# A change to a kernel

A Trainium2 kernel in raw Bass. Each change is traced through the code before it is run; then its result is given, and at the end why.

## The inputs

From the reference program:

~~~python
D_MODEL = 1024
BATCH = 1
SEQ = 512
DEPTH = 1
CHUNK = 64
MEM_LEN = 256
EPS = 1e-6
NEG = -1e30
FOX_HEAD_DIM = 64
D_FOX = 3 * D_MODEL // 4
FOX_HEADS = D_FOX // FOX_HEAD_DIM
Q_BLOCK = 128
D_S5 = 3 * D_MODEL // 4
S5_GROUP = 16
S5_GROUPS = D_S5 // S5_GROUP
S5_STATE = 64
D_MEM = D_MODEL // 2
MEM_HEADS = 4
MEM_HEAD_DIM = D_MEM // MEM_HEADS
N_BRANCH = 3
IN_SIZES = (D_FOX, D_FOX, D_FOX, FOX_HEADS, D_FOX,
            D_S5, D_S5,
            D_MEM, D_MEM,
            N_BRANCH * D_MODEL)
N_IN = sum(IN_SIZES)
DEPTH_2 = 2
HEAD_DIM = 64
A_Q_HEADS = 8
A_KV_HEADS = 2
B_GROUPS = ((128, 1), (512, 4), (2048, 16))
B_HEADS = 4
N_B = len(B_GROUPS)
D_FF = 4 * D_MODEL
GRID_W = 64
ROPE_THETA = 10000.0
A_Q_W = A_Q_HEADS * HEAD_DIM
A_KV_W = A_KV_HEADS * HEAD_DIM
B_W = B_HEADS * HEAD_DIM
IN_SIZES_2 = [A_Q_W, A_KV_W, A_KV_W] + [B_W] * (3 * N_B) + [D_MODEL, D_MODEL]
IN_W = sum(IN_SIZES_2)
IN_SPLITS = [int(v) for v in np.cumsum(IN_SIZES_2)[:-1]]
def setup_inputs(seed=0):
    out = dict(first_inputs(seed))
    for name, value in second_inputs(seed + 1).items():
        if name != "x":
            out[name + "_2"] = value
    return out
def setup_inputs(seed=0):
    import zlib
    import numpy as np
    out = dict(_drawn_inputs(seed))
    spreads = {}
    factors = {'g_norm': 8.0,
     'g_mem_norm': 8.0,
     'g_final': 2.84,
     'b_merge': 8.0,
     'lam_re': 64.0,
     'lam_im': 64.0,
     'log_step': 64.0,
     's5_b_re': 64.0,
     's5_b_im': 64.0,
     's5_c_re': 64.0,
     's5_c_im': 64.0,
     'b_glu': 8.0,
     'g_mix_2': 5.105,
     'q_norm_a_2': 8.0,
     'k_norm_a_2': 8.0,
     'q_norm_b_2': 8.0,
     'k_norm_b_2': 8.0}
    for name, (base, spread) in spreads.items():
        noise = np.random.default_rng([zlib.crc32(name.encode()), seed]).standard_normal(out[name].shape)
        drawn = base * np.exp(spread * noise) if base else spread * noise
        out[name] = __import__('jax').numpy.asarray(drawn.astype(out[name].dtype))
    for name, factor in factors.items():
        out[name] = (out[name] * factor).astype(out[name].dtype)
    return out
~~~

## The kernel

This version passes the check below. Parts that the changes do not touch are left out, as marked.

~~~python
import math
import numpy as np
import concourse.bass as bass
from concourse import mybir
F32 = mybir.dt.float32
F32R = mybir.dt.float32r
I32 = mybir.dt.int32
ALU = mybir.AluOpType
ACT = mybir.ActivationFunctionType
AX_X = mybir.AxisListType.X
P = 128
SEQ = 512
TT = SEQ // P
# ... lines 14 to 17 left out
SLOTS = 3
# ... lines 19 to 26 left out
PARTS = G5 // G6
# ... lines 28 to 30 left out
LAYERS = 2
# ... lines 32 to 44 left out
        self.sem = sem
# ... lines 46 to 48 left out
        self.K = K
# ... lines 50 to 72 left out
class Kit:
# ... lines 74 to 80 left out
        self.last = {}
        self.seen = {e: {} for e in ("sync", "tensor", "vector", "scalar")}
        self.rms_count = 0
        self.pool_turns = {}
        self.sync_turns = {}
        self.landings = {}
        self.deep = set()
        self.position = {}
        self.half_at = {}
    def sig(self, name):
        if name not in self.signals:
            self.signals[name] = Signal(self.nc.alloc_semaphore(name))
        return self.signals[name]
    def link(self, engine, name, ins):
        s = self.sig(name)
        s.total += 1
        ins.then_inc(s.sem, 1)
        engine.wait_ge(s.sem, s.total)
    def stage(self, entry=None, tensor_entry=None):
        return Stage(self, dict(self.last if entry is None else entry), tensor_entry)
    def close(self, **last):
        for engine, signal in last.items():
            self.last[engine] = (signal.sem, signal.total)
    def slot(self, i):
        kt, w = self.slabs[i][1], self.slabs[i][2]
        return self.ring[:, i % SLOTS, 0:kt * w].rearrange("p (k n) -> p k n", k=kt)
    def half(self, i, c):
        if i in self.deep:
            return [r.rearrange("p k n -> p (k n)").rearrange("p (k n) -> p k n", k=KD // 2)[:, 2 * c:2 * c + 2, :]
                    for r in self.whole(i)]
        b = self.position[(i, c)] % HALVES
        return [r[:, b // 2, 0:self.slabs[i][1], b % 2 * P:(b % 2 + 1) * P] for r in (self.ring_hi, self.ring_lo)]
    def whole(self, i):
        j = self.half_of[i] // 2
        kt = KD if i in self.deep else self.slabs[i][1]
        return [r[:, j % 2, 0:kt, :] for r in (self.ring_hi, self.ring_lo)]
    def next_slab(self, i):
        i += 1
        while i in self.ada_slab:
            i += 1
        return i
    def slab_here(self, engine, i):
        engine.wait_ge(self.sig(f"slab_landed{i % SLOTS}").sem, 16 * self.landings[i])
    def third_split(self, i):
        split = [j for j in range(i, len(self.slabs)) if self.slabs[j][3]]
        return self.half_of[split[2]]
    def turn_before(self, half, f):
        self.pool_turns.setdefault(half, []).append(f)
    def weight_here(self, engine, key):
        if key[1] is None:
            self.slab_here(engine, key[0])
        else:
            engine.wait_ge(self.sig("half_split").sem, self.position[(key[0], min(key[1], 1))] + 1)
    def weight_used(self, key, sem, value):
        if key[1] is None:
            self.done[key[0]] = (sem, value)
        else:
            for c in (0, 1) if key[1] == 2 else (key[1],):
                self.half_done[self.position[(key[0], c)]] = (sem, value)
def load_weights(K, sp):
    for i, (src, _, _, _) in enumerate(K.slabs):
        for turn in K.sync_turns.get(i, ()):
            turn(sp)
        if i >= SLOTS:
            j = i - SLOTS
            if K.slabs[j][3]:
                sp.wait_ge(K.sig("half_split").sem, K.position[(j, 1)] + 1)
# ... lines 148 to 154 stand in the diff
                rows = slice(s * HD, (s + 1) * HD) if s < 2 else slice(0, P)
                blocks = slice(0, 4) if s < 2 else slice(4, 6)
                sp.dma_start(K.slot(i)[rows, blocks, :], part).then_inc(landed, 16)
def split_weights(K, pool):
    nc = K.nc
    hi_done, lo_done = K.sig("half_high"), K.sig("half_split")
    for j in range(len(K.half_at)):
# ... lines 162 to 168 stand in the diff
        if j >= HALVES:
            pool.wait_ge(*K.half_done[j - HALVES])
            if c == 0 and (i in K.deep) != (K.half_at[j - HALVES][0] in K.deep):
                pool.wait_ge(*K.half_done[j - HALVES + 1])
        nc.gpsimd.tensor_scalar(hi, raw, 1.0, 1.0, ALU.mult, ALU.mult).then_inc(hi_done.sem, 1)
        pool.wait_ge(hi_done.sem, j + 1)
        nc.gpsimd.tensor_tensor(lo, raw, hi.bitcast(F32), ALU.subtract).then_inc(lo_done.sem, 1)
def plan_slabs(K, T):
    halves = 0
    landed = [0] * SLOTS
    K.first = {}
    def add(name, w, rows, col0, cols, split=True, part=None, pairs=False, width=SLAB_W, below=None):
        nonlocal halves
        for c in range(0, cols, width):
            if part is not None and c // width != part:
                continue
            n = min(width, cols - c)
            cols_of = w[rows[0]:rows[1], col0 + c:col0 + c + n]
            if pairs:
                half = (rows[1] - rows[0]) // 2
                ap = [cols_of[s * half:(s + 1) * half].rearrange("(k d) n -> d k n", d=HD) for s in range(2)]
            else:
                ap = [cols_of.rearrange("(k p) n -> p k n", p=P)]
            deep = (rows[1] - rows[0]) // P
            if below is not None:
                ap.append(below[0][0:below[1], col0 + c:col0 + c + n].rearrange("(k p) n -> p k n", p=P))
                deep += below[1] // P
            slot = len(K.slabs) % SLOTS
            landed[slot] += len(ap)
            K.landings[len(K.slabs)] = landed[slot]
            K.first.setdefault(name, len(K.slabs))
            if split:
                K.half_of[len(K.slabs)] = halves
                K.position[(len(K.slabs), 0)], K.position[(len(K.slabs), 1)] = halves, halves + 1
                halves += 2
                if width == SEQ:
                    K.deep.add(len(K.slabs))
            K.slabs.append((ap, deep, n, split))
    K.ada_after = {}
    K.ada_order = []
    K.ada_slab = {}
    n_ada = [0, 0]
    def ada(l):
        i = n_ada[l]
        if i == 24:
            return
        n_ada[l] += 1
        last = len(K.slabs) - 1
        key = (last, 1) if K.slabs[last][3] else (last, None)
        K.ada_after[key] = len(K.slabs)
        K.ada_slab[len(K.slabs)] = (l, i)
        K.ada_order.append((l, i))
        K.done[len(K.slabs)] = (K.sig("ada_scaled").sem, l * 24 + i + 1)
        add(f"ada{l}{i}", T["w_ada_2"][l], (0, D), 0, 6 * D, False, part=i)
    w = T["w_in"][0]
    dm = (0, D)
    add("u", w, dm, O_U, 768)
    add("gs", w, dm, O_GS, 768)
    add("q", w, dm, O_Q, 768)
    add("k", w, dm, O_K, 768)
    add("f", w, dm, O_F, SLAB_W)
    add("v", w, dm, O_V, 768)
    for i in range(3):
        add(f"glu_z{i}", T["w_glu"][0], (0, 768), 0, 768, False, part=i)
        if i != 1:
            ada(0)
    add("gf", w, dm, O_GF, 768)
    add("qm", w, dm, O_QM, 512)
    for i in range(2):
        add("mk", T["w_mem_kv"][0], dm, 0, 512, False, part=i)
        ada(0)
    for i in range(2):
        add("mv", T["w_mem_kv"][0], dm, 512, 512, False, part=i)
        if i < 1:
            ada(0)
    add("gm", w, dm, O_GM, 512)
    for mp in range(4):
        for b, (pw, rows) in enumerate((("w_proj_fox", 768), ("w_proj_s5", 768), ("w_proj_mem", 512))):
            add(f"merge{mp}{b}g", w, dm, O_GL + D * b, D, part=mp)
            add(f"merge{mp}{b}p", T[pw][0], (0, rows), 0, D, part=mp)
            one, other = (len(K.slabs) - 2, 1), (len(K.slabs) - 1, 0)
            K.position[one], K.position[other] = K.position[other], K.position[one]
            if (mp, b) != (3, 2):
# ... lines 252 to 258 stand in the diff
        for g in range(6):
            for s in range(2):
                add(f"qkv{l}", w2, (512 * s, 512 * s + 512), 0, 3072, part=g, width=SEQ)
        for mp in range(4):
            add(f"m{l}{mp}ga", w2, dm, 3072, D, part=mp)
            add(f"m{l}{mp}gb", w2, dm, 4096, D, part=mp)
        for mp in range(4):
# ... lines 266 to 272 stand in the diff
                if what == 1:
                    add(f"ff1{l}{kg}{c}", T["w_ff1_2"][l], dm, 0, FF, part=4 * kg + c)
                else:
                    add(f"ff2{l}{kg}{c}", T["w_ff2_2"][l], (D * kg, D * kg + D), 0, D, part=c)
                if l == 0 and (kg, c) != (0, 0) and (what, kg, c) != (1, 0, 1) and n_ada[1] < 20:
                    ada(0 if n_ada[0] < 24 else 1)
                if l == 1 and what == 1 and (kg, c) in ((0, 2), (0, 3), (1, 0), (1, 1)):
                    ada(1)
    K.half_at = {h: key for key, h in K.position.items()}
    if n_ada != [24, 24] or K.ada_order != sorted(K.ada_order):
        raise ValueError(f"slabs of ada: {n_ada}")
def ada_scale(K, e, slab):
    l, i = K.ada_slab[slab]
    n = l * 24 + i
    w = K.slot(slab)
    K.slab_here(e, slab)
    for k in range(KD):
        ins = K.nc.scalar.activation(w[:, k, :], w[:, k, :], ACT.Copy, scale=K.c_act[:, k:k + 1])
    ins.then_inc(K.sig("ada_products").sem, 1)
def ada_add(K, e, slab):
    l, i = K.ada_slab[slab]
    n = l * 24 + i
    e.wait_ge(K.sig("ada_products").sem, n + 1)
    if n >= 2:
        e.wait_ge(K.sig("ada_summed").sem, n - 1)
    K.nc.vector.tensor_reduce(K.ada_acc[:, n % 2, :], K.slot(slab).rearrange("p k n -> p n k"), AX_X, ALU.add
                              ).then_inc(K.sig("ada_scaled").sem, 1)
def ada_sum(K, pe, slab, bank):
    l, i = K.ada_slab[slab]
    n = l * 24 + i
    pe.wait_ge(K.sig("ada_scaled").sem, n + 1)
    if n >= 1:
        pe.wait_ge(K.sig("ada_taken").sem, n)
    for c in range(2):
        ins = K.nc.tensor.matmul(K.ps[:, bank, 2 * (n % 2) + c:2 * (n % 2) + c + 1], K.ada_acc[:, n % 2, c * P:(c + 1) * P],
                                 K.ones[:, 0:1], start=True, stop=True)
    ins.then_inc(K.sig("ada_summed").sem, 1)
def ada_take(K, e, slab, bank):
    l, i = K.ada_slab[slab]
    n = l * 24 + i
    e.wait_ge(K.sig("ada_summed").sem, n + 1)
    K.nc.vector.tensor_tensor(K.ada[:, l, 2 * i:2 * i + 2], K.ps[:, bank, 2 * (n % 2):2 * (n % 2) + 2],
                              K.b_ada[l][:, 2 * i:2 * i + 2], ALU.add).then_inc(K.sig("ada_taken").sem, 1)
def tiles_stage(K, tiles, banks, act=None, dve=None, act_on=None, after=None, entry=None, arriving=None, tensor_entry=None, act_lead=4,
                also=None, ahead=None, ada_bank=7, late=None, entry_at=None, waits=None, ada_lead=2, ada_lag=3):
    nc, ps = K.nc, K.ps
    made, taken, between = (K.sig(s) for s in ("tile_made", "tile_taken", "act_to_dve"))
    m0, t0, b0 = made.total, taken.total, between.total
    after = after or {}
    N = len(tiles)
    final = {}
    for n, t in enumerate(tiles):
        for m in t:
            if m[5] is not None:
                final[m[5]] = n
                K.weight_used(m[5], made.sem, m0 + n + 1)
    ada = {}
    for key, n in final.items():
        if key in K.ada_after:
            ada.setdefault(max(n - ada_lead, 0), []).append(K.ada_after[key])
    for slabs in ada.values():
        slabs.sort()
    if ada and dve is None:
        raise ValueError("ada's slabs belong to stages in which VectorE takes the tiles")
    rest = [s for n in range(N - ada_lag, N) for s in ada.get(n, [])]
    if late is not None:
        late += rest
    bufs = (ada_bank if ada else 8) // banks
    both = act is not None and dve is not None
    on = [n for n in range(N) if act_on is None or act_on(n)]
# ... lines 343 to 346 left out
    with K.stage(entry, arriving[2] if arriving else tensor_entry) as block:
        @block.tensor
        def _(pe):
# ... lines 350 to 372 left out
            for n, t in enumerate(tiles):
# ... lines 374 to 387 left out
                for s in ada.get(n - ada_lag, []):
# ... lines 389 to 392 left out
        if act is None and (ada or also is not None):
            @block.scalar
            def _(e):
                for n in range(N):
                    for s in ada.get(n, []):
# ... lines 398 to 400 left out
        if act is not None:
            @block.scalar
            def _(e):
                j = 0
                for n in range(N):
# ... lines 406 to 411 left out
                    for s in ada.get(n, []):
                        ada_scale(K, e, s)
        if dve is not None:
            @block.vector
            def _(e):
                for n in range(N):
# ... lines 418 to 423 left out
                    for s in ada.get(n - ada_lag, []):
                        ada_take(K, e, s, ada_bank)
                    for s in ada.get(n, []):
# ... lines 427 to 434 left out
        K.close(scalar=between)
    n_ada = sum(len(x) for x in ada.values())
    K.sig("ada_taken").total += n_ada
    K.close(tensor=made, vector=taken)
    if n_ada:
        K.close(ada=K.sig("ada_taken"))
class Stream:
    def __init__(self, K, tiles, banks, take, arriving=None, also=None):
        self.K, self.tiles, self.banks, self.take_one = K, tiles, banks, take
# ... lines 444 to 455 left out
        K = self.K
# ... lines 457 to 476 left out
    def take(self, e, upto):
        while (self.took + 1) * self.size <= upto:
            n = self.took
            e.wait_ge(self.made.sem, self.m0 + n + 1)
            self.take_one(e, n, self.K.ps[:, self.banks[n], :]).then_inc(self.taken.sem, 1)
            self.took += 1
            if self.also is not None:
                self.also(e, n)
def products(bank, rows, cols, pairs, key):
    return [(bank, rows, cols, a, b, key, i == 0, i == len(pairs) - 1) for i, (a, b) in enumerate(pairs)]
def column_tiles(K, slab0, n_tiles, kt, rhs, n=SEQ, bank=0):
    out = []
    for m in range(n_tiles):
# ... lines 490 to 499 left out
        else:
            w = K.slot(s)
# ... lines 502 to 521 left out
def norm_stage(K, src, gain, dst, shift, sums, last, twice=None, banks=(7, 6, 1)):
# ... lines 523 to 540 left out
    with K.stage(tensor_entry={}) as block:
# ... lines 542 to 610 left out
        def _(e):
# ... lines 612 to 621 left out
            for k in range(KD):
                if k >= 2:
                    e.wait_ge(low.sem, l0 + k - 1)
                v.scalar_tensor_tensor(tmp[:, k % 2, :], src[:, k, :], gain[:, k:k + 1],
# ... lines 626 to 629 left out
            if twice is not None:
                e.wait_ge(copied.sem, c0 + 1)
                for k in range(KD):
                    ins = v.scalar_tensor_tensor(twice[2][:, k, :], src[:, k, :], twice[1][:, k:k + 1], outer_rstd[:, :],
# ... lines 634 to 644 left out
    K.close(tensor=spread)
    before = dict(K.last)
    K.close(scalar=high, vector=low)
    if twice is not None:
        outer.total += 1
        K.close(vector=outer)
    return low, l0, before, 1
def attention_stage(K, steps, probs, turned, first_slab, stream=None, paces=None):
# ... lines 653 to 655 left out
    S, M, X, I, Q, T, C, V, N = (K.sig(s) for s in names)
# ... lines 657 to 705 left out
    with K.stage() as block:
        @block.tensor
        def _(pe):
# ... lines 709 to 711 left out
            for i in range(U + LAG + 1):
# ... lines 713 to 752 left out
                if 0 <= j < U:
# ... lines 754 to 758 left out
                    elif j >= O_BUFS:
# ... lines 760 to 769 left out
        def _(e):
            for i in range(U + LAG + 1):
                if stream is not None:
                    stream.take(e, paces[i])
# ... lines 774 to 784 left out
                if stream is not None:
                    stream.take(e, paces[i + 1] if GROUPS == 1 else (paces[i] + paces[i + 1]) // 2)
# ... lines 787 to 801 left out
                if stream is not None and i == U + LAG:
                    stream.take(e, paces[-1])
# ... lines 804 to 852 left out
    K.close(tensor=V, scalar=C, vector=N)
def wide_attention_stage(K, steps, probs, turned, stream, paces):
# ... lines 855 to 857 left out
    S, M, X, I, Q, T, C, V, N = (K.sig(s) for s in names)
# ... lines 859 to 863 left out
    with K.stage() as block:
# ... lines 865 to 904 left out
        def _(e):
            for i in range(U + 1):
# ... lines 907 to 922 left out
                stream.take(e, paces[i][0])
            stream.take(e, paces[U][2])
# ... lines 925 to 954 left out
    K.close(tensor=V, scalar=C, vector=N)
# ... lines 956 to 982 left out
def s5_stages(K, T, arriving):
# ... lines 984 to 1021 left out
    pad = R("pad", [H5, G6, P + 112], 73728)
# ... lines 1023 to 1038 left out
    K.fox = dict(qA=qA, kA=kA, vS=vS, forget=forget, causal=causal, memn=memn, here=here, load_forget=load_forget)
# ... lines 1040 to 1062 left out
    U_N, GS_N, Q_N, K_N, F_N, V_N = 0, 6, 12, 18, 24, 25
# ... lines 1064 to 1070 left out
    def take(e, n, ps):
        if n < GS_N:
            return nc.scalar.activation(uP[:, n, :].rearrange("p (s c) -> p s c", s=CH),
                                        ps.rearrange("p (c s) -> p s c", s=CH), ACT.Copy)
        if n < Q_N:
            if n == GS_N:
                e.wait_ge(xa.sem, 16)
            return nc.scalar.activation(K.gate[:, n - GS_N, :], ps, ACT.Copy)
        if n == F_N:
            return nc.scalar.activation(flog, ps[0:FOX_H, :], ACT.Identity, bias=K.b_forget[:, 0:1])
        slot = slot_of(n)
        if n < F_N:
            if aways[slot]:
                e.wait_ge(away[slot].sem, 16 * aways[slot])
            return nc.scalar.activation(staged[:, slot, :], ps, ACT.Copy, scale=FOX_D ** -0.5 if n < K_N else 1.0)
        t = (n - V_N) % TT
        if t == 0:
            for x in (slot, slot + 1):
                e.wait_ge(away[x].sem, 16 * aways[x])
        rows = staged[:, slot:slot + 2, :].rearrange("p a n -> p (a n)")
        return nc.scalar.activation(rows[:, t * SLAB_W:(t + 1) * SLAB_W], ps[:, 0:SLAB_W], ACT.Copy)
    def also(e, n):
# ... lines 1093 to 1095 left out
        if Q_N <= n < F_N:
            slot = slot_of(n)
            dst, m = (sq, n - Q_N) if n < K_N else (sk, n - K_N)
            e.wait_ge(stream.taken.sem, stream.t0 + n + 1)
            e.dma_start(dst[m * P:(m + 1) * P, :], staged[:, slot, :]).then_inc(away[slot].sem, 16)
            aways[slot] += 1
        if n >= V_N and (n - V_N) % TT == TT - 1:
            slot, i = slot_of(n), (n - V_N) // TT
            e.wait_ge(stream.taken.sem, stream.t0 + n + 1)
            e.dma_start(sv[:, :, i * SLAB_W:(i + 1) * SLAB_W],
                        staged[:, slot:slot + 2, :].rearrange("p a n -> p (a n)").rearrange("p (t n) -> p t n", t=TT)
                        ).then_inc(away[slot].sem, 16)
            aways[slot] += 1
    stream = Stream(K, tiles, [6 + n % 2 for n in range(len(tiles))], take, arriving, also)
    END = 24 * len(tiles)
    START, W_MADE = 264, 300
    turn_at = [(START if n == 0 else W_MADE + 66 * (n - 1) + 24) for n in range(PARTS)]
    pad_at = [(W_MADE if n == 0 else W_MADE + 66 * (n - 1) + 54) for n in range(PARTS)]
    out_at = [W_MADE + 66 * (n + 1) for n in range(4)] + [660, 720]
# ... lines 1115 to 1146 left out
    def next_turn(sp, n):
        sp.wait_ge(y_made.sem, n + 1)
        if n + 2 < PARTS:
# ... lines 1150 to 1163 left out
    for n in range(PARTS):
        K.sync_turns.setdefault(min(slab_at(out_at[n]) + 3, K.first["glu_z0"]), []).append(lambda sp, n=n: next_turn(sp, n))
    K.sync_turns.setdefault(K.first["glu_z0"], []).append(lambda sp: load_y(sp, PARTS - 1))
    K.sync_turns.setdefault(K.first["glu_z2"] + 1, []).append(spread_forget)
    before = dict(K.last)
    part = lambda n: slice(n * G6, (n + 1) * G6)
    shape2 = [P, G6, NC5]
    with K.stage(before, arriving[2]) as block:
        @block.tensor
        def _(pe):
# ... lines 1174 to 1199 left out
                stream.feed(pe, pad_at[n])
                pe.wait_ge(w_made.sem, n + 1)
                if n >= 1:
                    pe.wait_ge(pad_copied.sem, n)
                for g in range(G6):
                    ins = nc.tensor.matmul(ps[0:H5, g // 4, (g % 4) * P:(g % 4 + 1) * P], bb1[:, n * G6 + g, :],
                                           W[n % 2][:, g, 0:CH, :], start=True, stop=True)
                ins.then_inc(pad_made.sem, 1)
            turn_part(0)
            pad_part(0)
            for n in range(PARTS):
                pe.wait_ge(bkT_copied.sem, n + 1)
                pe.wait_ge(u_back[n % 2].sem, 16 * CH * (n // 2 + 1))
                if n >= 1:
                    pe.wait_ge(scan_made.sem, n)
                for g in range(G6):
                    ins = nc.tensor.matmul(ps[:, 4, g * NC5:(g + 1) * NC5], BkT[:, g, :], U[n % 2][:, g, :],
                                           start=True, stop=True)
                ins.then_inc(drive_made.sem, 1)
                if n + 1 < PARTS:
                    turn_part(n + 1)
                    pad_part(n + 1)
                stream.feed(pe, out_at[n])
                pe.wait_ge(state_made.sem, n + 1)
                pe.wait_ge(laid.sem, 16 * CH * (n + 1))
                if n >= 1:
                    pe.wait_ge(y_copied.sem, n)
                for g in range(G6):
                    out = ps[:, 5, g * NC5:(g + 1) * NC5]
                    nc.tensor.matmul(out, TT5[:, g, :], U[n % 2][:, g, :], start=True, stop=False)
                    ins = nc.tensor.matmul(out, W[n % 2][:, g, 1:CH + 1, :], H[:, g, :], start=False, stop=True)
                ins.then_inc(y_made.sem, 1)
            stream.feed(pe, END)
        @block.scalar
        def _(e):
            e.dma_start(K.scratch_x.rearrange("(t p) n -> p t n", p=P), K.xT[:, :, :]).then_inc(xa.sem, 16)
            stream.take(e, 144)
            e.wait_ge(ready.sem, 3)
            nc.scalar.activation(tB[:, :, :], tE[:, :, :], ACT.Sin, scale=-TURN).then_inc(acted.sem, 1)
            nc.scalar.activation(tC[:, :, :], tE[:, :, :], ACT.Sin, scale=0.5 * TURN).then_inc(acted.sem, 1)
            stream.take(e, START - 24)
            def copy_turned(n):
                e.wait_ge(bk_turned.sem, n + 1)
                if n >= 1:
                    e.wait_ge(drive_made.sem, n)
                nc.scalar.activation(BkT[:, :, :], ps[:, 2:4, :].rearrange("p b n -> p (b n)").rearrange(
                    "p (g n) -> p g n", g=G6), ACT.Copy).then_inc(bkT_copied.sem, 1)
                stream.take(e, turn_at[n])
            def make_sines(n):
                e.wait_ge(angles.sem, n + 1)
                nc.scalar.activation(sinj[n % 2], cosj[n % 2][:, :, :], ACT.Sin, scale=TURN).then_inc(sines.sem, 1)
                nc.scalar.activation(half[:, :, :], cosj[n % 2][:, :, :], ACT.Sin, scale=0.5 * TURN
                                     ).then_inc(sines.sem, 1)
                e.wait_ge(sines.sem, 2 * n + 2)
                K.link(e, "act_step", nc.scalar.activation(half[:, :, :], half[:, :, :], ACT.Square, scale=2.0 ** 0.5))
                nc.scalar.activation(cosj[n % 2][:, :, :], half[:, :, :], ACT.Copy, bias=1.0, scale=-1.0
                                     ).then_inc(cosines.sem, 1)
            def lay_toeplitz(n):
                e.wait_ge(pad_made.sem, n + 1)
                if n >= 1:
                    e.wait_ge(laid.sem, 16 * CH * n)
                nc.scalar.activation(pad[:, :, 112:240], ps[0:H5, 0:2, :].rearrange("p b n -> p (b n)").rearrange(
                    "p (g n) -> p g n", g=G6), ACT.Copy).then_inc(pad_copied.sem, 1)
                stream.take(e, pad_at[n])
                e.wait_ge(pad_copied.sem, n + 1)
                if n >= 1:
# ... lines 1266 to 1273 stand in the diff
            copy_turned(0)
            make_sines(0)
            for n in range(PARTS):
                e.wait_ge(drive_made.sem, n + 1)
                if n >= 1:
                    e.wait_ge(state_made.sem, n)
                swapped(ps[:, 4, :].rearrange("p (g c) -> p g c", g=G6), drive_swapped)
                lay_toeplitz(n)
                if n + 1 < PARTS:
                    copy_turned(n + 1)
                    make_sines(n + 1)
                e.wait_ge(scan_made.sem, n + 1)
                swapped(Gs[:, :, :], scan_swapped)
                stream.take(e, pad_at[n + 1] if n + 1 < PARTS else out_at[n] - 24)
                e.wait_ge(y_made.sem, n + 1)
                if n >= 1:
                    e.wait_ge(y_out[(n - 1) % 2].sem, 16 * CH * ((n - 1) // 2 + 1))
                nc.scalar.activation(Y[:, :, :], ps[:, 5, :].rearrange("p (g c) -> p g c", g=G6), ACT.Copy
                                     ).then_inc(y_copied.sem, 1)
                stream.take(e, out_at[n])
            def gelu_of(t):
                e.wait_ge(d_done.sem, t + 1)
                nc.scalar.activation(yP[:, t, :], yP[:, t, :], ACT.Gelu_apprx_tanh).then_inc(gelu.sem, 1)
            for x in away:
                e.wait_ge(x.sem, 16 * 3)
            e.dma_start(qA[:, :, :], sq.rearrange("(t p) n -> p t n", p=P)).then_inc(qb.sem, 16)
            e.dma_start(kA[:, :, :], sk.rearrange("(t p) n -> p t n", p=P)).then_inc(qb.sem, 16)
            e.dma_start(memn[:, :, :], T["mem"][0].rearrange("(t p) d -> p t d", p=P)).then_inc(K.sig("mem_loaded").sem, 16)
            rest = END - out_at[-1]
            stream.take(e, END - rest * 3 // 4)
            step = lambda i: K.link(e, "act_step", i)
            step(nc.scalar.activation(fw[:, 2, :], flog, ACT.Abs))
            step(nc.scalar.activation(fw[:, 2, :], fw[:, 2, :], ACT.Exp, scale=-1.0))
            nc.scalar.activation(fw[:, 2, :], fw[:, 2, :], ACT.Ln, bias=K.one[0:FOX_H, 0:1]).then_inc(ln.sem, 1)
            stream.take(e, END - rest // 2)
            gelu_of(0)
            gelu_of(1)
            stream.take(e, END - rest // 4)
            gelu_of(2)
            gelu_of(3)
            stream.take(e, END)
            gelu_of(4)
            gelu_of(5)
            for x in away:
                e.wait_ge(x.sem, 16 * aways[away.index(x)])
            e.dma_start(vS[:, :, :], sv).then_inc(qb.sem, 16)
        @block.vector
        def _(e):
            step = lambda ins: K.link(e, "dve_step", ins)
            e.wait_ge(loaded.sem, 16 * 9)
            v.tensor_scalar(lamn[:, 2, :], K.ones[0:G5, :], lscol[:, 0:1], None, ALU.mult).then_inc(spread.sem, 1)
            e.wait_ge(turned.sem, 1)
            step(v.tensor_copy(lam[:, :, :], K.ps[:, 0, 0:3 * G5].rearrange("p (i g) -> p i g", i=3)))
            e.wait_ge(turned.sem, 2)
            flat = C1[:, :, :].rearrange("p g h -> p (g h)")
            cps = K.ps[:, 1:3, :].rearrange("p b n -> p (b n)")
            v.tensor_copy(flat[0:P5], cps[0:P5, 0:G5 * H5])
            v.tensor_scalar(flat[P5:P], cps[P5:P, 0:G5 * H5], -1.0, None, ALU.mult).then_inc(ready.sem, 1)
            e.wait_ge(turned.sem, 3)
            v.tensor_scalar(B2[:, 0:24, :], K.ps[:, 3, 0:384].rearrange("p (g h) -> p g h", h=H5), -1.0, None,
                            ALU.mult)
            step(v.tensor_scalar(B2[:, 24:48, :], K.ps[:, 4, 0:384].rearrange("p (g h) -> p g h", h=H5), -1.0, None,
                                 ALU.mult))
            one = lambda a: a[:, 0, :]
            exact_exp(K, e, lam[:, 2, :], lam[:, 2, :], one(tA), one(tB), one(tC))
            step(v.tensor_tensor(one(tD), lam[:, 0, :], lam[:, 2, :], ALU.mult))
# ... lines 1340 to 1347 left out
            step(v.memset(tD[:, 0, :], 1.0))
            times = lambda n: tD[:, n, :].unsqueeze(1).broadcast_to([P, n, G5])
            for n in (1, 2, 4):
                step(v.tensor_tensor(tD[:, n + 1:2 * n + 1, :], tD[:, 1:n + 1, :], times(n), ALU.mult))
            step(v.tensor_copy(mag8[:, :], tD[:, CH, :]))
            step(v.tensor_tensor(tE[:, :, :], angle8[:, :].unsqueeze(1).broadcast_to([P, CH + 1, G5]), kk, ALU.mult))
            to_whole_turns(K, e, tE[:, :, :], tA[:, :, :]).then_inc(ready.sem, 1)
            e.wait_ge(ready.sem, 3)
            step(v.tensor_copy(angle8[:, :], tE[:, CH, :]))
            e.wait_ge(acted.sem, 2)
            step(v.tensor_tensor(tC[:, :, :], tC[:, :, :], tC[:, :, :], ALU.mult))
            step(v.tensor_scalar(tC[:, :, :], tC[:, :, :], -2.0, 1.0, ALU.mult, ALU.add))
            step(v.tensor_tensor(pow_re[:, :, :], tC[:, :, :], tD[:, :, :], ALU.mult))
            step(v.tensor_tensor(pow_im[:, :, :], tB[:, :, :], tD[:, :, :], ALU.mult))
            nr, den, q = tA[:, 0, :], tA[:, 1, :], tA[:, 2, :]
            lr, li = lam[:, 0, :], lam[:, 1, :]
            step(v.tensor_scalar(nr, pow_re[:, 1, :], 1.0, None, ALU.subtract))
            step(v.tensor_tensor(den, lr, lr, ALU.mult))
            step(v.tensor_tensor(q, li, li, ALU.mult))
            step(v.tensor_tensor(den, den, q, ALU.add))
            step(v.reciprocal(den, den))
            step(v.tensor_tensor(f_re[:, :], nr, lr, ALU.mult))
            step(v.tensor_tensor(q, pow_im[:, 1, :], li, ALU.mult))
            step(v.tensor_tensor(f_re[:, :], f_re[:, :], q, ALU.add))
            step(v.tensor_tensor(f_re[:, :], f_re[:, :], den, ALU.mult))
            step(v.tensor_tensor(f_im[:, :], pow_im[:, 1, :], lr, ALU.mult))
            step(v.tensor_tensor(q, nr, li, ALU.mult))
            step(v.tensor_tensor(f_im[:, :], f_im[:, :], q, ALU.subtract))
            step(v.tensor_tensor(f_im[:, :], f_im[:, :], den, ALU.mult))
            def input_table(g):
                fr, fi = (x[:, g].unsqueeze(2).broadcast_to([P, g.stop - g.start, H5]) for x in (f_re, f_im))
                x1, x2 = X3[:, 0, g], X3[:, 1, g]
                v.tensor_tensor(x1, B2[:, g], fi, ALU.mult)
                step(v.tensor_tensor(x2, B1[:, g], fi, ALU.mult))
                v.tensor_tensor(B1[:, g], B1[:, g], fr, ALU.mult)
                step(v.tensor_tensor(B2[:, g], B2[:, g], fr, ALU.mult))
                v.tensor_tensor(B1[:, g], B1[:, g], x1, ALU.add)
                return v.tensor_tensor(B2[:, g], B2[:, g], x2, ALU.subtract)
            step(input_table(part(0)))
            def combine(out, re, im, m1, m2, n, count):
                shape = [P, G6, count, H5]
                x = t1[:, :, 0:count, :]
                fr = re[:, 0:count, part(n)].rearrange("p k g -> p g k")
                fi = im[:, 0:count, part(n)].rearrange("p k g -> p g k")
                step(v.tensor_tensor(out, fr.unsqueeze(3).broadcast_to(shape),
                                     m1[:, part(n), :].unsqueeze(2).broadcast_to(shape), ALU.mult))
                step(v.tensor_tensor(x, fi.unsqueeze(3).broadcast_to(shape),
                                     m2[:, part(n), :].unsqueeze(2).broadcast_to(shape), ALU.mult))
                return v.tensor_tensor(out, out, x, ALU.add)
            def drive_table(n):
                if n >= 1:
                    e.wait_ge(bk_turned.sem, n)
                combine(Bk[:, :, :, :], pow_re, pow_im, bb1, bb2, n, CH).then_inc(bk_made.sem, 1)
            def angle_table(n):
                x = cosj[n % 2][:, :, :]
                step(v.tensor_tensor(x, angle8[:, part(n)].unsqueeze(2).broadcast_to(shape2),
                                     K.counts[:, 0:NC5].unsqueeze(1).broadcast_to(shape2), ALU.mult))
                to_whole_turns(K, e, x, tmp[:, :, :]).then_inc(angles.sem, 1)
            def out_table(n):
                if n >= 2:
                    e.wait_ge(y_made.sem, n - 1)
                combine(W[n % 2][:, :, :, :], pow_re, pow_im, C1, C2, n, CH + 1).then_inc(w_made.sem, 1)
                if n == 0:
                    v.memset(rho[:, :, 0:1], 0.0)
                step(v.tensor_copy(rho[:, :, 1:NC5], mag8[:, part(n)].unsqueeze(2).broadcast_to([P, G6, NC5 - 1])))
            def add_skip(n):
                e.wait_ge(y_back[n % 2].sem, 32 * (n // 2 + 1))
# ... lines 1415 to 1424 stand in the diff
                co, si = cosj[n % 2][:, :, :], sinj[n % 2]
                drive = ps[:, 4, :].rearrange("p (g c) -> p g c", g=G6)
                if n + 1 < PARTS:
                    drive_table(n + 1)
                if n + 1 < PARTS:
                    angle_table(n + 1)
                e.wait_ge(angles.sem, min(n + 2, PARTS))
                e.wait_ge(drive_swapped.sem, n + 1)
                e.wait_ge(cosines.sem, n + 1)
                step(v.tensor_tensor(tmp[:, :, :], X[:, :, :], si, ALU.mult))
                step(v.tensor_tensor(X[:, :, :], drive, co, ALU.mult))
                step(v.tensor_tensor(tmp[:, :, :], tmp[:, :, :], X[:, :, :], ALU.add))
                flat = lambda x: x[:, :, :].rearrange("p g c -> p (g c)")
                v.tensor_tensor_scan(flat(Gs), flat(rho), flat(tmp), 0.0, ALU.mult, ALU.add).then_inc(scan_made.sem, 1)
                if n + 1 < PARTS:
                    e.wait_ge(scan_made.sem, n + 1)
                    out_table(n + 1)
                e.wait_ge(scan_made.sem, n + 1)
                step(v.tensor_tensor(co, Gs[:, :, :], co, ALU.mult))
                e.wait_ge(scan_swapped.sem, n + 1)
                step(v.tensor_tensor(tmp[:, :, :], X[:, :, :], si, ALU.mult))
                if n >= 1:
                    e.wait_ge(y_made.sem, n)
                v.memset(H[:, :, 0:1], 0.0)
                v.tensor_tensor(H[:, :, 1:NC5], co[:, :, 0:NC5 - 1], tmp[:, :, 0:NC5 - 1], ALU.subtract
                                ).then_inc(state_made.sem, 1)
                if n >= 2:
                    add_skip(n - 2)
            add_skip(PARTS - 2)
            e.wait_ge(y_made.sem, PARTS)
            step(v.tensor_scalar(fw[:, 1, :], flog, 0.0, None, ALU.min))
            e.wait_ge(ln.sem, 1)
            step(v.tensor_tensor(fw[:, 1, :], fw[:, 1, :], fw[:, 2, :], ALU.subtract))
            step(v.memset(fw[:, 3, :], 1.0))
            step(v.tensor_tensor_scan(fw[:, 0, :], fw[:, 3, :], fw[:, 1, :], 0.0, ALU.mult, ALU.add))
            v.tensor_scalar(fw[:, 4, :], fw[:, 0, :], -1.0, None, ALU.mult).then_inc(sm.sem, 1)
            add_skip(PARTS - 1)
    K.sig("pad_cleared").total += 1
    loaded.total += 16 * 9
    turned.total += 4
    ready.total += 4
    acted.total += 2
    for g in (bk_made, w_made, angles, scan_made, state_made, d_done, bk_turned, pad_made, drive_made, y_made, bkT_copied,
              pad_copied, drive_swapped, scan_swapped, y_copied):
        g.total += PARTS
    sines.total += 2 * PARTS
    laid.total += 16 * CH * PARTS
    us.total += 16
    xa.total += 16
    for n in range(4):
        away[n].total += 16 * aways[n]
    for g in (ln, sm):
        g.total += 1
    fr.total += 32
    qb.total += 48
    K.sig("mem_loaded").total += 16
    gelu.total += 6
    K.close(vector=d_done, tensor=stream.made, scalar=gelu)
    arriving = (gelu, 0, {}, 1)
    tiles = []
    for i in range(3):
        tiles += column_tiles(K, K.first[f"glu_z{i}"], 2, 6, yP)
    th = [R("glu_tmp", [P, SEQ], 83968)[:, :], K.xT[:, 7, :]]
    gated = K.y_s5
    def glu_act(e, n, ps):
        nc.scalar.activation(gated[:, n, :], K.gate[:, n, :], ACT.Tanh, scale=0.5)
        return nc.scalar.activation(th[n % 2], ps[:, 0, :], ACT.Tanh, bias=K.half_b_glu[:, n:n + 1], scale=0.5)
# ... lines 1492 to 1498 left out
    tiles_stage(K, tiles, 1, act=glu_act, dve=glu_dve, arriving=arriving, act_lead=2, late=late, ada_lead=0)
# ... lines 1500 to 1522 left out
    K.g_norm, K.g_mem_norm, K.g_final = col("g_norm", 8), col("g_mem_norm", 8), col("g_final", 8)
    K.s5_d = col("s5_d", 6)
    K.g_mix = [col("g_mix_2", 8, 8 * l) for l in range(LAYERS)]
    K.g_mlp = [col("g_mlp_2", 8, 8 * l) for l in range(LAYERS)]
    K.c_col = col("c_2", 8)
    K.b_ada = [K.cols[:, 1, 48 * l:48 * l + 48] for l in range(LAYERS)]
# ... lines 1529 to 1628 left out
    K.close(loads=ld, tensor=spread, xdve=by_dve, xact=by_act, cols=cols)
    arriving = (low, 0, dict(K.last), 1)
    K.close(scalar=high, vector=low)
# ... lines 1632 to 1642 left out
    K.close(vector=ha, scalar=si)
    return arriving
def fox_stages(K, T, late):
# ... lines 1646 to 1650 left out
    K.ident_half = ident_half[:, :]
    K.qm = [K.xT[:, 6, :], K.xT[:, 7, :]] + [R(f"qm{i}", [P, SEQ], 36864 + 2048 * i)[:, :] for i in range(2)]
    K.memT = R("memT", [P, KD, MEM], 40960)
    squares = R("mem_squares", [P, D], 45056)
    nar = K.narrow
    def take(e, n, x):
        if n < 6:
            return nc.scalar.activation(K.xT[:, n, :], x, ACT.Copy)
        return nc.scalar.activation(K.qm[n - 6], x, ACT.Copy, scale=MEM_D ** -0.5)
    tiles = column_tiles(K, K.first["gf"], 6, KD, K.hT) + column_tiles(K, K.first["qm"], 4, KD, K.hT)
    stream = Stream(K, tiles, [(6, 5, 7)[n % 3] for n in range(10)], take)
# ... lines 1662 to 1665 left out
    before = {name: x for name, x in K.last.items() if name != "ada"}
    with K.stage(before, {}) as block:
# ... lines 1668 to 1685 left out
        def _(e):
# ... lines 1687 to 1696 left out
            stream.take(e, 24)
# ... lines 1698 to 1701 left out
            stream.take(e, 72)
# ... lines 1703 to 1721 left out
    K.close(tensor=turned, scalar=scaled, vector=copied, store=stored, loads=K.sig("fox_loaded"))
# ... lines 1723 to 1749 left out
    K.close(stream=stream.taken)
# ... lines 1751 to 1754 left out
def mem_stages(K, T):
# ... lines 1756 to 1767 left out
    for i in range(2):
        s = K.first["mv"] + 2 * i
        w = K.slot(s)
# ... lines 1771 to 1787 left out
    tiles_stage(K, tiles, 1, dve=dve, also=also, ada_bank=6, late=last, ada_lag=5)
# ... lines 1789 to 1792 left out
    stream = Stream(K, column_tiles(K, K.first["gm"], 4, KD, K.hT), [(7, 6, 5)[n % 3] for n in range(4)],
                    lambda e, n, x: nc.scalar.activation(gm[:, n, :], x, ACT.Copy))
# ... lines 1795 to 1819 left out
    K.close(stream=stream.taken)
    before = dict(K.last)
# ... lines 1822 to 1835 left out
    K.close(vector=gated, scalar=tanh)
# ... lines 1837 to 1863 left out
def merge_tiles(K, branches, n_pairs, names):
    tiles = []
    for mp in range(n_pairs):
        for b, (highs, lows, _, _) in enumerate(branches):
            g, p = names(mp, b)
# ... lines 1869 to 1875 left out
def merge_stage(K, branches, names, bias, merged, tmp, parts, tensor_entry):
# ... lines 1877 to 1879 left out
    def place(n):
        mp, b, j = n // (2 * nb), n // 2 % nb, n % 2
        return 2 * mp + j, b
# ... lines 1883 to 1902 left out
    tiles_stage(K, merge_tiles(K, branches, 4, names), 2, act=act, dve=dve, tensor_entry={}, entry_at=(2, tensor_entry),
                waits=waits)
# ... lines 1905 to 1911 left out
def block_one(K, T, arriving):
    nc, R = K.nc, K.region
    v = nc.vector
    K.y_s5 = R("y_s5", [P, 6, SEQ], 87552)
    K.y_fox = R("y_fox", [P, 6, SEQ], 75264)
    K.y_mem = R("y_mem", [P, 4, SEQ], 67072)
    late = s5_stages(K, T, arriving)
    fox_stages(K, T, late)
    before, branches = mem_stages(K, T)
# ... lines 1921 to 1924 left out
    merge_stage(K, branches,
                lambda mp, b: (K.first[f"merge{mp}{b}g"], K.first[f"merge{mp}{b}p"]), K.half_b_merge, merged, tmp, split, before)
    K.close(x_back=K.sig("x_back"))
# ... lines 1928 to 1961 left out
    K.outer = (xq, (squared, summed), sums, [[square[:, n % 2, x, :] for n in (KD - 2, KD - 1)] for x in range(2)])
QK = {0: 0, 1: 0, 2: 1, 3: 2, 4: 3, 6: 4, 7: 5, 9: 6, 10: 7}
def qkv_stage(K, l, rope, gn, arriving):
# ... lines 1965 to 1976 left out
    before = dict(K.last)
# ... lines 1978 to 2001 left out
    with K.stage(before, arriving[2]) as block:
# ... lines 2003 to 2029 left out
        def _(e):
            for i in range(12):
# ... lines 2032 to 2045 left out
                elif i == 2:
# ... lines 2047 to 2092 left out
    K.tok, K.pairs, K.av, K.bv = tok, pairs, av, bv
    K.close(tensor=MA, scalar=VT, vector=DO)
def turn_stage(K, turn, stream, paces):
# ... lines 2096 to 2102 left out
    with K.stage(entry, tensor_entry={}) as block:
        @block.tensor
        def _(pe):
# ... lines 2106 to 2110 left out
            for n, (src, _, after) in enumerate(turn):
# ... lines 2112 to 2117 left out
                for b, x in enumerate(src):
# ... lines 2119 to 2122 left out
        def _(e):
            e.wait_ge(K.sig("x_spilled").sem, K.sig("x_spilled").total)
            stream.take(e, paces[0])
            for n in range(len(turn)):
# ... lines 2127 to 2129 left out
                stream.take(e, paces[n + 1])
# ... lines 2131 to 2139 left out
    K.close(tensor=made, scalar=acted, vector=taken)
def rope_loads(K, T, l):
    rl = K.sig("rope_loaded")
    rope, gn = K.region(f"rope{l}", [P, 4, TT, HD], 78848), K.region(f"gn{l}", [P, 8, HD], 76800)
    K.rope = rope, gn
    with K.stage() as block:
        @block.scalar
        def _(e):
            e.dma_start(rope[:, :, :, :], T["const_rope"].rearrange("p (a t d) -> p a t d", a=4, t=TT)
                        ).then_inc(rl.sem, 16)
            src = [T["q_norm_a_2"][l:l + 1, :], T["k_norm_a_2"][l:l + 1, :]]
            for gi in range(3):
                src += [T["q_norm_b_2"][l, gi:gi + 1, :], T["k_norm_b_2"][l, gi:gi + 1, :]]
            for i, a in enumerate(src):
                e.dma_start(gn[:, i, :], a.broadcast_to([P, HD])).then_inc(rl.sem, 16)
def mix_gains(K, e, l):
    v, gains, ada, ga = K.nc.vector, K.gains, K.ada[:, l, :], K.sig("gains_ready")
    e.wait_ge(K.sig("ada_taken").sem, 24 * l + 12)
    K.link(e, "gains_ready", v.scalar_tensor_tensor(gains[:, 0, :], ada[:, 8:16], 1.0, K.g_mix[l], ALU.add, ALU.mult))
    x = v.tensor_scalar(gains[:, 2, :], ada[:, 16:24], 0.5, None, ALU.mult)
# ... lines 2160 to 2163 left out
def layer(K, T, l):
# ... lines 2165 to 2167 left out
    ada = K.ada[:, l, :]
    ga = K.sig("gains_ready")
    rope, gn = K.rope
    K.close(gains=ga)
    if l == 0:
        xq, squared, sums, last = K.outer
        arriving = norm_stage(K, xq, gains[:, 3, :], K.hT, ada[:, 0:8], sums[1], last[1],
                              (squared, K.g_final, K.xT, sums[0], last[0]), banks=(2, 3, None))
    else:
        arriving = norm_stage(K, K.xT, gains[:, 0, :], K.hT, ada[:, 0:8], K.sums, K.square_last, banks=(0, 1, 6))
# ... lines 2178 to 2194 left out
    for mp in range(4):
        for b in "ab":
            tiles += column_tiles(K, K.first[f"m{l}{mp}g{b}"], 2, KD, K.hT)
    stream = Stream(K, tiles, [(6, 5, 7)[(n + 1) % 3] if n < 10 else 7 - n % 2 for n in range(16)],
                    lambda e, n, ps: nc.scalar.activation(gates[n], ps, ACT.Tanh, scale=0.5))
# ... lines 2200 to 2235 left out
    K.close(loads=ml)
# ... lines 2237 to 2293 left out
    K.close(stream=stream.taken)
# ... lines 2295 to 2322 left out
    before = dict(K.last)
    tiles_stage(K, tiles, 2, dve=mix_dve, also=mix_high, waits={(0, 0): (al.sem, al0 + 4), (0, 12): (yl.sem, yl0 + 2)})
# ... lines 2325 to 2331 left out
    K.close(x_back=xb, vector=xl, scalar=xh)
    def residual(m, ps, gate):
        return v.scalar_tensor_tensor(K.xT[:, m, :], ps[:, 0, :], gate[:, m:m + 1], K.xT[:, m, :], ALU.mult, ALU.add)
    K.sums = R(f"squares_summed{l}", [P, SEQ], 97664)[:, :]
    square = R(f"squared{l}", [P, 2, SEQ], 84992)
    K.square_last = square[:, 0, :]
# ... lines 2338 to 2340 left out
    def mlp_gain(e, n):
        if n == KD - 1:
# ... lines 2343 to 2345 left out
            v.scalar_tensor_tensor(gains[:, 1, :], ada[:, 32:40], 1.0, K.g_mlp[l], ALU.add, ALU.mult).then_inc(ga.sem, 1)
# ... lines 2347 to 2349 left out
    K.close(gains=ga)
    arriving = norm_stage(K, K.xT, gains[:, 1, :], K.hT, ada[:, 24:32], K.sums, K.square_last)
# ... lines 2352 to 2355 left out
    tiles, place, after, ended, made = [], [], {}, {}, 0
# ... lines 2357 to 2368 left out
    def ff_dve(e, n, ps):
        what, q, m, j = place[n]
        if what == 2:
            x = residual(m, ps, ada[:, 40:48])
# ... lines 2373 to 2384 left out
    tiles_stage(K, tiles, 1, act=ff_act, dve=ff_dve, act_on=lambda n: place[n][0] == 1, after=after, ahead=next_gains,
                arriving=arriving)
def turn_back_stage(K):
    v = K.nc.vector
    K.xo = K.region("xo", [P, TT, D], 0)
# ... lines 2390 to 2394 left out
    tiles_stage(K, tiles, 1, dve=lambda e, n, ps: v.tensor_copy(K.xo[:, n // 2, (n % 2) * 512:(n % 2 + 1) * 512],
                                                                ps[:, 0, :]))
# ... lines 2397 to 2404 left out
def build(nc, T, out):
    K = Kit(nc)
    K.const = nc.alloc_sbuf_tensor("const", [P, 3 * P + 64], F32)
    K.ident, K.ones, K.swap = (K.const[:, i * P:(i + 1) * P] for i in range(3))
    K.counts = K.const[:, 3 * P:3 * P + 64]
    K.cols = nc.alloc_sbuf_tensor("cols", [P, 2, P], F32)
    K.eps = nc.alloc_sbuf_tensor("eps", [P, 1], F32)
    K.one = K.ones[:, 0:1]
    K.b_forget = nc.alloc_sbuf_tensor("b_forget_col", [FOX_H, 1], F32)
    K.half_b_glu = nc.alloc_sbuf_tensor("half_b_glu", [P, 6], F32)
    K.half_b_merge = nc.alloc_sbuf_tensor("half_b_merge", [P, 24], F32)
    K.c_act = nc.alloc_sbuf_tensor("c_act", [P, KD], F32)
    K.ada = nc.alloc_sbuf_tensor("ada", [P, LAYERS, 48], F32)
    K.ada_acc = nc.alloc_sbuf_tensor("ada_acc", [P, 2, SLAB_W], F32)
    K.gains = nc.alloc_sbuf_tensor("gains", [P, 4, KD], F32)
    K.narrow = nc.alloc_sbuf_tensor("narrow", [P, 14, TT], F32)
    K.g_both = K.narrow[:, 10:12, :].rearrange("p a b -> p (a b)")
    K.eps_squared = K.narrow[:, 12, 0:1]
    K.rowsum = nc.alloc_sbuf_tensor("rowsum", [P, 4, 2], F32)
    K.rowrec = nc.alloc_sbuf_tensor("rowrec", [P, 4, 2], F32)
    K.small = nc.alloc_sbuf_tensor("small", [P, 2, 4, 16], F32)
    K.negmax = nc.alloc_sbuf_tensor("negmax", [P, 4, 2], F32)
    K.rowmax = nc.alloc_sbuf_tensor("rowmax", [P, 4, 2], F32)
    x_at = nc.sbuf_base
    K.xT = nc.alloc_sbuf_tensor("xT", [P, KD, SEQ], F32)
# ... lines 2430 to 2432 left out
    K.x_high = nc.alloc_sbuf_tensor_at("x_high", [P, KD, SEQ], F32R, offset=x_at)
    K.hT = tuple(nc.alloc_sbuf_tensor(f"hT_{x}", [P, KD, SEQ], F32R) for x in ("high", "low"))
    K.ring = nc.alloc_sbuf_tensor("ring", [P, SLOTS, SLAB], F32)
    K.ring_hi, K.ring_lo = (nc.alloc_sbuf_tensor(f"ring_{x}", [P, 2, KD, SLAB_W], F32R) for x in ("high", "low"))
# ... lines 2437 to 2511 left out
~~~

## The check

Each version is built for the chip and then run in the instruction-level simulator with its race detector on. The run must end, and the outputs must be finite and agree with the reference within bounds. A version can fail by a data race, a semaphore race, a deadlock, NaN or inf, wrong values, a read of memory that it has not written, or a refusal by the build. The simulator fills memory that was never written with NaN and refuses most reads of bytes that still belong to an earlier tile.

## Change 1, to the kernel above

~~~diff
--- before.py
+++ after.py
@@ -148,7 +148,10 @@
             else:
                 sp.wait_ge(*K.done[j])
         landed = K.sig(f"slab_landed{i % SLOTS}").sem
-        if len(src) == 1:
+        if i == 0:
+            sp.dma_start(K.slot(i)[:, :, 0:P], src[0][:, :, 0:P]).then_inc(K.sig("first_half_landed").sem, 16)
+            sp.dma_start(K.slot(i)[:, :, P:2 * P], src[0][:, :, P:2 * P]).then_inc(landed, 16)
+        elif len(src) == 1:
             sp.dma_start(K.slot(i), src[0]).then_inc(landed, 16)
         else:
             for s, part in enumerate(src):
@@ -162,7 +165,9 @@
         i, c = K.half_at[j]
         for turn in K.pool_turns.get(j, ()):
             turn(pool)
-        if c == 0:
+        if j == 0:
+            pool.wait_ge(K.sig("first_half_landed").sem, 16)
+        elif c == 0 or j == 1:
             K.slab_here(pool, i)
         raw = K.slot(i)[:, 2 * c:2 * c + 2, :] if i in K.deep else K.slot(i)[:, :, c * P:(c + 1) * P]
         hi, lo = K.half(i, c)
@@ -252,7 +257,7 @@
                 ada(0)
     for i in range(4):
         add("out", T["w_out"][0], dm, 0, D, part=i)
-        if i == 1:
+        if i in (0, 2):
             ada(0)
     for l in range(LAYERS):
         w2 = T["w_in_2"][l]
@@ -266,7 +271,7 @@
             add(f"m{l}{mp}p", T["w_branch_a_2"][l], (0, 512), 0, D, part=mp, pairs=True, below=(T["w_branch_b_2"][l], 256))
         for i in range(4):
             add(f"out{l}", T["w_out_2"][l], dm, 0, D, part=i)
-            if l == 0 and i < 3:
+            if l == 0 and i in (0, 2):
                 ada(0)
         for what, kg in FF_ORDER:
             for c in range(4):
@@ -1266,8 +1271,8 @@
                     e.wait_ge(y_made.sem, n)
                 for r in range(CH):
                     e.dma_start(TT5[r * H5:(r + 1) * H5, :, :], pad[:, :, r * H5:r * H5 + P]).then_inc(laid.sem, 16)
-                    if n == PARTS - 1 and r % 3 == 2:
-                        stream.take(e, out_at[n - 1] + 24 * (r // 3 + 1))
+                    if n == PARTS - 1 and r == 3:
+                        stream.take(e, out_at[n - 1] + 24)
             def swapped(src, signal):
                 nc.scalar.activation(X[0:P5], src[P5:P], ACT.Copy)
                 nc.scalar.activation(X[P5:P], src[0:P5], ACT.Copy, scale=-1.0).then_inc(signal.sem, 1)
@@ -1415,10 +1420,10 @@
                 v.scalar_tensor_tensor(yP[:, n, :], uT[n % 2][:, :], K.s5_d[:, n:n + 1], yP[:, n, :], ALU.mult, ALU.add
                                        ).then_inc(d_done.sem, 1)
             e.wait_ge(us.sem, 16)
+            v.memset(pad[:, :, 0:112], 0.0).then_inc(K.sig("pad_cleared").sem, 1)
             drive_table(0)
+            out_table(0)
             angle_table(0)
-            v.memset(pad[:, :, 0:112], 0.0).then_inc(K.sig("pad_cleared").sem, 1)
-            out_table(0)
             input_table(slice(G6, G5)).then_inc(ready.sem, 1)
             e.wait_ge(ready.sem, 4)
             for n in range(PARTS):
~~~

### Trace

**Step 1. The hunks in order.**
- Hunk 1, `load_weights`: slab 0 loads as two column halves. The first signals the new semaphore `first_half_landed`, the second `slab_landed0`.
- Hunk 2, `split_weights`: turn j=0 waits on `first_half_landed`, turn j=1 also does `slab_here`.
- Hunk 3, `plan_slabs`: ada slabs follow "out" i=0 and 2 instead of i=1.
- Hunk 4: ada slabs follow "out0" i=0 and 2 instead of 0, 1, 2.
- Hunk 5, `lay_toeplitz`: for the last part, one `stream.take` at r=3 replaces two at r=2 and r=5.
- Hunk 6, VectorE: the `pad` memset moves ahead of `drive_table(0)`, and `out_table(0)` ahead of `angle_table(0)`.

**Step 2. Hunks 1 and 2, counts.** Slab 0 is "u": one AP, so `landings[0] = 1`. After the change `slab_landed0` still gets one increment of 16, from the second DMA. `first_half_landed` gets 16 and nothing else. Does Pool read bytes that have not landed? `half_at[0]` is (0,0) and `half_at[1]` is (0,1); the merge swap moves only later positions. Turn 0 reads columns 0:P after `first_half_landed` 16. Turn 1 reads P:2P after `slab_here(pool, 0)`, which waits 16 on `slab_landed0`. The two DMAs have separate semaphores, so neither's partial count can pass for the other's; the Trainium skill's DMA page warns of exactly that when two DMAs in flight share one semaphore. With the 256-wide slab the two slices cover every column.

**Step 3. Reuse of slot 0.** Slab 3 loads after `half_split` reaches `position[(0,1)] + 1` = 2. Pool's lo of turn 1 comes after its wait for the second landing and after turn 0's lo. Both DMAs have therefore landed and both reads have finished before slab 3 writes, and its increment takes `slab_landed0` from 16 to 32 after the 16 was waited on. The interleaved strips of the two halves share no byte. Closed.

**Step 4. Hunks 3 and 4, totals.** Layer-0 adas: glu 2, mk 2, mv 1, merge 12−1 = 11, so 16 before "out". Old: 16+1+3 = 20. New: 16+2+2 = 20. The feed-forward rule then starts from the same `n_ada = [20, 0]`, so the closing check sees [24, 24] and the order stays sorted.

**Step 5. Does a load cycle arise around "out"?** Let out0 be slab X. New order: X out0, X+1 ada16, X+2 out1, X+3 out2, X+4 ada17, X+5 out3.
- X+1 reuses the slot of X−2, a merge "g" slab, and needs only its split halves.
- X+2 reuses X−1, merge "p"; X+3 reuses X, after out0's split.
- X+4 reuses X+1 and waits `K.done[X+1]`, that is `ada_scaled` ≥ 17.
- X+5 reuses X+2, after out1's split.

With eight column tiles, two per slab, and default lead 2, ada16 is scaled at max(1−2,0) = 0 and ada17 at 5−2 = 3. VectorE's add for ada16 sits at tile 0, needing X+1 landed. Nothing there needs X+4 or X+5. out3 is wanted at tile 6, by which point the wait for X+4 is met.

**Step 6. The ada buffers.** `ada_acc` and the PSUM columns alternate by n%2. For n=17 `ada_add` waits `ada_summed` ≥ 16, covering indices 0 to 15, all before this stage. Sums come at n=3 and n=6 with lag 3, inside eight tiles. `ada_sum` for n=17 waits `ada_taken` ≥ 17, and ada16 is taken at tile 3. The stage already held an ada slab, so `bufs` is unchanged. This stage's call is among the lines left out; if its lead or lag differ, the same formulas still apply.

**Step 7. Consumers of the ada values.** `mix_gains` for l=0 waits 12, already met earlier. `mlp_gain` at n == KD−1 = 7 needs `ada[:, 32:40]`, indices 16 to 19. In the out0 stage ada18 is at tile 0 and ada19 at tile 3, taken at tile 6. The old last ada there also came after i=2, so this final take has not moved later.

**Step 8. Shifted slab indices.** From "out" i=1 to "out0" i=1 slabs move one index up, so slots rotate. `slot`, `landings` and `done` are keyed by index, and `landings` is rebuilt by `add`. Halves depend only on split slabs, so `position` is unchanged. Tile builders must skip gaps: the old "out" had one gap after i=1 and "out1" has none, which a fixed stride cannot serve, and `next_slab` skips any ada. Queue turns keyed in this range lie in lines left out, so nothing is claimed of them.

**Step 9. Hunk 5, the stream.** PARTS is 6 and CH 8. `out_at = [366, 432, 498, 564, 660, 720]`. With 24 products per tile, 27 tiles are taken at 660. The take at r=3 asks 684, giving 28 tiles; the old code reached 29 at 708. Can TensorE starve? After the drive of n=5 it feeds to 720, tiles 27 to 29, in banks 6 and 7 alternately. Tile 28 needs 26 taken, tile 29 needs 27 taken; 28 taken tiles include both. TensorE therefore passes that feed.

**Step 10. The rest of that round.** ScalarE issues all eight `laid` DMAs, so `laid` still reaches 16·8·6. It waits `scan_made`, which depends on VectorE and the swap already issued, then takes to 696 (29 tiles) and, after `y_made`, to 720 (30). The later `away` waits of 16·3 follow the same 30 tiles as before. Eventual issue counts match.

**Step 11. Hunk 6, pad.** Does the earlier memset overtake a reader or writer of those bytes? It still follows `e.wait_ge(us.sem, 16)`. `drive_table(0)` and `angle_table(0)` contain no wait on another engine for n=0, so no cross-engine order is lost. Their operands (`pow_re`, `bb1`, `t1`, `tmp`, `cosj`, `Bk`) are used again in every later round while `pad` is live, so they cannot share its cleared columns. Readers: ScalarE's DMAs follow `pad_made`, which follows `w_made` ≥ 1, produced by `out_table(0)` after the memset.

**Step 12. Hunk 6, order of tables.** `drive_table(0)` ends with an unwaited add reading `t1`. `out_table(0)` first writes W[0] through `step`, whose wait precedes the next write of `t1`, so that later completion separates them. `out_table` ends with a stepped `rho` copy before `angle_table` writes. `angle_table(0)` now ends directly before `input_table(slice(G6, G5))`, whose first write is `X3`. Would `X3` share bytes with `tmp`? The region offsets are left out; `cosj[0]` is live through, so it cannot be shared. The operands shown are different names, and no true dependence exists: `input_table` reads `f_re`, `f_im`, `B1`, `B2`. TensorE sees `w_made` earlier and ScalarE `angles` later, and VectorE waits for neither engine before the loop, so no cycle.

**Step 13. Weighing.** No fault was found on the printed lines. The riskiest new access is Pool's read of slab 0's first half while the second half is in flight, closed by `pool.wait_ge(K.sig("first_half_landed").sem, 16)` and the added `j == 1` wait. Residual doubt rests on unseen region offsets and unseen turns keyed by slab index. The forecast is a pass.

Verdict before the run: it passes the check (chance of passing: 87 in 100).

### Result

The version passed the check.

## Why change 1 passed

A near version failed with a data race:

~~~text
RaceCondition: Single-core race (core 0)
READ(pad_283) without proper synchronization with prior op WRITE(pad_283) which is DVE instruction #116, but this READ is only synchronized with DVE instructions through #115. The current op is SDMA packets on HWDGE queue of Activation (qActDynamicHW) engines 0,1,2,3,4,5,6,7,8,9,10,11,12,13,14,15 (#2 on engine 0).
Prior Instruction I-2101 : DVE Memset out=[dt.float32@pad_283_set:[[1920, 16], [240, 8], [1, 112]]] mode=Const constant=0  update:S[pad_cleared]++1
[cut]
~~~

From that version to this one:

~~~diff
--- before.py
+++ after.py
@@ -258,5 +258,5 @@
     for i in range(4):
         add("out", T["w_out"][0], dm, 0, D, part=i)
-        if i == 1:
+        if i in (0, 2):
             ada(0)
     for l in range(LAYERS):
@@ -270,6 +270,4 @@
         for mp in range(4):
             add(f"m{l}{mp}p", T["w_branch_a_2"][l], (0, 512), 0, D, part=mp, pairs=True, below=(T["w_branch_b_2"][l], 256))
-            if l == 0 and mp == 1:
-                ada(0)
         for i in range(4):
             add(f"out{l}", T["w_out_2"][l], dm, 0, D, part=i)
@@ -1423,8 +1421,8 @@
                                        ).then_inc(d_done.sem, 1)
             e.wait_ge(us.sem, 16)
+            v.memset(pad[:, :, 0:112], 0.0).then_inc(K.sig("pad_cleared").sem, 1)
             drive_table(0)
             out_table(0)
             angle_table(0)
-            v.memset(pad[:, :, 0:112], 0.0).then_inc(K.sig("pad_cleared").sem, 1)
             input_table(slice(G6, G5)).then_inc(ready.sem, 1)
             e.wait_ge(ready.sem, 4)
~~~

The easiest place to break is the clearing of `pad[:, :, 0:112]`. ScalarE's DMAs `pad[:, :, r * H5:r * H5 + P]` read those zeros, yet no printed line waits on `pad_cleared`.

The order comes indirectly. ScalarE waits `pad_made`. TensorE raises that after `pe.wait_ge(w_made.sem, n + 1)`, and VectorE raises `w_made` at the end of `combine` in `out_table(0)`. The zeros are therefore covered by `w_made` if the memset comes before `out_table(0)` in VectorE's program. This version puts it ahead of `drive_table(0)`. The stepped waits after it in `combine` then complete before `w_made`. The starting kernel had it just before `out_table(0)`, so the same signal covered it.

The near version kept the memset after `out_table(0)` and `angle_table(0)`. Its message names that Memset (DVE instruction #116) and an ACT-queue DMA read synchronized only through #115. That fits ScalarE's wait on `angles`, which `angle_table(0)` raises just before the memset (the mapping of #115 is likely, not printed).

The deciding rule is from code and message: a wait covers only instructions up to the one that increments the semaphore. The near version's fault on a chip is not run, and this pass settles nothing there.

The trace in hindsight. The forecast was right. Step 11 decided it: readers follow `pad_made`, "which follows `w_made` ≥ 1", raised after the memset. Step 13 named the slab 0 halves as riskiest, while the near version failed on the `pad` order.

Step 8 is false in "From "out" i=1 to "out0" i=1 slabs move one index up": "out" i=2 is X+3 both before and after, as step 5's own list gives for the new order.

Steps 6, 8, 9 and 12 lean on left-out lines: the out stage's arguments, the tile builders, `feed`, the region offsets. The pass settles those doubts for the simulator run only.

To carry over. When a memset is moved among VectorE work and no wait names its own semaphore, find the later VectorE signal that its readers reach through other engines, and check that the memset still precedes the instruction raising it.
